# A change to a kernel

A Trainium2 kernel in Tile for eight cores. Each change is traced through the code before it is run; then its result is given, and at the end why.

## The inputs

From the reference program:

~~~python
D_MODEL = 2048
BATCH = 1
SEQ = 256
DEPTH = 2
N_EVEN = (DEPTH + 1) // 2
N_ODD = DEPTH // 2
DN_ALPHA = (2.0 * DEPTH) ** 0.25
DN_BETA = (8.0 * DEPTH) ** -0.25
LN_EPS = 1e-5
CS_BLOCK = 128
POOL_WIDTH = D_MODEL // 2
POOL_WINDOWS = (2, 4, 8, 16)
POOL_GROUPS = len(POOL_WINDOWS)
POOL_GROUP_DIM = POOL_WIDTH // POOL_GROUPS
SB_HEADS = 8
SB_HEAD_DIM = (D_MODEL - POOL_WIDTH) // SB_HEADS
SB_WIDTH = SB_HEADS * SB_HEAD_DIM
SB_BLOCK = 128
EVEN_IN = POOL_WIDTH + 3 * SB_WIDTH
EVEN_MIX = POOL_WIDTH + SB_WIDTH
SGU_WIDTH = D_MODEL
SGU_GROUPS = 8
SGU_GROUP_DIM = SGU_WIDTH // SGU_GROUPS
SGU_CHUNK = 128
ODD_IN = 2 * SGU_WIDTH
FFN_DIM = 5632
N_EXPERTS = 8
TOP_K = 2
EXPERT_DIM = 1408
kernel_name = 'hybrid_pool_stickbreak_sgu_moe_deepnorm'
_first_inputs = setup_float32
_narrow_inputs = setup_float32
~~~

The reference program's inputs, by name, type and shape, before any split over the cores:

~~~text
x: bfloat16 [1, 256, 2048]
even_w_in: bfloat16 [1, 2048, 4096]
even_pool_w: bfloat16 [1, 4, 256, 256]
even_pool_scale: bfloat16 [1, 1024]
even_w_out: bfloat16 [1, 2048, 2048]
even_ln1_g: bfloat16 [1, 2048]
even_ln1_b: bfloat16 [1, 2048]
even_ffn_w_gu: bfloat16 [1, 2048, 11264]
even_ffn_w_down: bfloat16 [1, 5632, 2048]
even_ln2_g: bfloat16 [1, 2048]
even_ln2_b: bfloat16 [1, 2048]
odd_w_in: bfloat16 [1, 2048, 4096]
odd_sgu_ln_g: bfloat16 [1, 2048]
odd_sgu_ln_b: bfloat16 [1, 2048]
odd_sgu_w: bfloat16 [1, 8, 128, 128]
odd_sgu_b: bfloat16 [1, 8, 128]
odd_w_out: bfloat16 [1, 2048, 2048]
odd_ln1_g: bfloat16 [1, 2048]
odd_ln1_b: bfloat16 [1, 2048]
odd_router: bfloat16 [1, 2048, 8]
odd_moe_w_gu: bfloat16 [1, 8, 2048, 2816]
odd_moe_w_down: bfloat16 [1, 8, 1408, 2048]
odd_ln2_g: bfloat16 [1, 2048]
odd_ln2_b: bfloat16 [1, 2048]
~~~

## The kernel

This version passes the check below. Parts that the changes do not touch are left out, as marked.

~~~python
import math
import numpy as np
from concourse import mybir
import concourse.bass as bass
BF = mybir.dt.bfloat16
F32 = mybir.dt.float32
I32 = mybir.dt.int32
ACT = mybir.ActivationFunctionType
ALU = mybir.AluOpType
AX = mybir.AxisListType
G8 = [list(range(8))]
ALPHA = 4.0 ** 0.25
EPS = 1e-5
NEG = -30000.0
A8 = ("core_a", "core_b", "hbm")
def input_shard_spec():
    return {
        "even_pool_w": (None, ("core_a", "core_b"), None, "hbm"),
        "even_pool_scale": (None, A8),
        "odd_sgu_ln_g": (None, A8),
        "odd_sgu_ln_b": (None, A8),
        "odd_sgu_w": (None, A8, None, None),
        "odd_sgu_b": (None, A8, None),
        "odd_moe_w_gu": (None, A8, None, None),
        "odd_moe_w_down": (None, A8, None, None),
    }
# ... lines 27 to 55 left out
def kernel(tc, ins, outs):
    nc = tc.nc
    V, S, P, T = nc.vector, nc.scalar, nc.gpsimd, nc.tensor
# ... lines 59 to 65 left out
    es = ExitStack()
    cpool = es.enter_context(tc.sbuf_pool(name="const", bufs=1))
    wa = es.enter_context(tc.sbuf_pool(name="wa", bufs=1))
    wb = es.enter_context(tc.sbuf_pool(name="wb", bufs=11))
    ap_ = es.enter_context(tc.sbuf_pool(name="acts", bufs=1))
# ... lines 71 to 73 left out
    def WA(name, n, off):
        return wa.tile([128, 16, n], BF, name=name, offset=off)
    def WB(name):
        return wb.tile([128, 2048], BF, name=name, tag="wb")
    SYNC, NOSYNC = mybir.DependencyClass.Sync, mybir.DependencyClass.NoSync
    def after(i, j, cls=NOSYNC):
        tc.add_manual_dep(i.ins, j.ins.name, mybir.DependencyInfo(cls, mybir.DependencyReason.DATA), reason="order")
    chain, pend = [], []
    DEPTH = 2.35
    hold = {"md"}
    def wload(us, out, in_, key=None):
        pend.append((us, out, in_, key))
    def emit(ev=None):
        us, out, in_, key = pend.pop(0)
        i = nc.sync.dma_start(out=out() if callable(out) else out, in_=in_)
        if us < .35:
            if chain:
                after(i, chain[-1][0])
            return 0
        if ev is not None:
            after(i, ev, SYNC)
        acc = 0.0
# ... lines 96 to 104 left out
    def loads(us, ev=None):
        while us > 0 and pend and pend[0][3] not in hold:
            us -= emit(ev)
            ev = None
    def need(key):
        while any(p[3] == key for p in pend):
            emit()
    x = ins["x"][0]
    cb = cpool.tile([128, 528], BF, name="cb")
    nc.scalar.dma_start(out=cb[:], in_=cb_d[:, :])
# ... lines 115 to 118 left out
    nc.sync.dma_start(out=xt1[:], in_=x[128:256, :])
    win = ins["even_w_in"][0].rearrange("(c p) f -> p c f", p=128)
    wqk = []
    for i in range(4):
# ... lines 123 to 127 left out
    cf = cpool.tile([128, 1088], F32, name="cf")
# ... lines 129 to 137 left out
    band = cpool.tile([128, 2, 256], BF, name="band")
    nc.sync.dma_start(out=band[:], in_=band_d[bass.ds(pid, 1)].rearrange("a p h t -> (a p) h t"))
    poolw = cpool.tile([128, 2, 128], BF, name="poolw")
    nc.sync.dma_start(out=poolw[:], in_=ins["even_pool_w"][0, 0].rearrange("(j p) d -> p j d", p=128))
    vrow = cpool.tile([128, 128], BF, name="vrow")
    prow = cpool.tile([16, 128], BF, name="prow")
    lnk = ("even_ln1", "even_ln2", "odd_ln1", "odd_ln2")
    for q, k in enumerate(lnk):
        for e, sfx in enumerate("gb"):
            nc.sync.dma_start(out=vrow[(2 * q + e) * 16:(2 * q + e + 1) * 16, :], in_=ins[f"{k}_{sfx}"][0].rearrange("(c p) -> c p", p=128))
    nc.sync.dma_start(out=prow[0:1, :], in_=ins["even_pool_scale"][0:1, :])
    brow = ap_.tile([128, 256], BF, name="brow", tag="brow")
    brz = ap_.tile([128, 512], BF, name="brz", tag="brz")
    wo = [WB("wo0"), WB("wo1")]
    nc.sync.dma_start(out=wo[0][:], in_=ins["even_w_out"][0, bass.ds(pid * 128, 128), :])
    nc.sync.dma_start(out=wo[1][:], in_=ins["even_w_out"][0, bass.ds(pid * 128 + 1024, 128), :])
    xo = WB("xo")
    for h in range(2):
        nc.sync.dma_start(out=xo[h * 16:(h + 1) * 16, :], in_=x[bass.ds(pid * 16 + h * 128, 16), :])
    gusrc = ins["even_ffn_w_gu"][0].rearrange("(c p) f -> p c f", p=128)
    fgu = []
    for g in range(2):
        t = WA(f"fgu{g}", 704, g * 22528)
        for c in range(0, 16, 4):
            for u in range(2):
                wload(1.09, t[:, c:c + 4, u * 352:(u + 1) * 352], gusrc[:, c:c + 4, bass.ds(pid * 704 + u * 5632 + g * 352, 352)])
        fgu.append(t)
    FJ = [(g, o, m) for g in range(2) for o, m in ((0, 128), (128, 128), (256, 96))]
    fd = [None] * 6
    lazy = {}
    def lz(key, mk, idx):
        def f():
            if key not in lazy:
                lazy[key] = mk()
            return idx(lazy[key])
        return f
    for j, (g, o, m) in enumerate(FJ):
        wload(1.59, lz(f"fd{j}", lambda j=j: WB(f"fd{j}"), lambda t, m=m: t[0:m, :]), ins["even_ffn_w_down"][0, bass.ds(pid * 704 + g * 352 + o, m), :], "fd")
    oh = cpool.tile([128, 8], F32, name="oh")
    wload(.1, oh[:], oh_d[bass.ds(pid, 1)].rearrange("a p e -> (a p) e"), "sm")
    rw = cpool.tile([128, 16, 8], BF, name="rw")
    wload(.9, rw[:], ins["odd_router"][0].rearrange("(c p) e -> p c e", p=128), "sm")
    sg = cpool.tile([128, 256], BF, name="sg")
    sb_ = cpool.tile([128, 256], BF, name="sb_")
    wload(.2, sg[:], ins["odd_sgu_ln_g"][0:1, :].broadcast_to([128, 256]), "sm")
    wload(.2, sb_[:], ins["odd_sgu_ln_b"][0:1, :].broadcast_to([128, 256]), "sm")
    sbs = cpool.tile([128, 128], BF, name="sbs")
    wload(.2, sbs[:], ins["odd_sgu_b"][0, 0:1, :].broadcast_to([128, 128]), "sm")
    sw = cpool.tile([128, 128], BF, name="sw")
    wload(.2, sw[:], ins["odd_sgu_w"][0, 0], "sm")
    mkbl = lambda: ap_.tile([8, 768], BF, name="bl", tag="g0")
    wload(.1, lz("bl", mkbl, lambda t: t[:, 0:256]), ins["odd_ln1_b"][0].rearrange("(r f) -> r f", r=8), "sm")
    wload(.1, lz("bl", mkbl, lambda t: t[0:4, 256:768]), ins["odd_ln2_b"][0].rearrange("(r f) -> r f", r=4), "sm")
    osrc = ins["odd_w_in"][0].rearrange("(c p) f -> p c f", p=128)
    for i in range(4):
        for u in range(2):
            wload(.8, lz(f"wodd{i}", lambda i=i: WB(f"wodd{i}"), lambda t, u=u: t[:].rearrange("p (c f) -> p c f", c=4)[:, :, u * 256:(u + 1) * 256]),
                  osrc[:, 4 * i:4 * i + 4, bass.ds(pid * 256 + u * 2048, 256)], "odd")
    def wodo_load(j):
        wload(1.59, lz(f"wodo{j}", lambda j=j: WB(f"wodo{j}"), lambda t: t[:]), ins["odd_w_out"][0, bass.ds(pid * 256 + j * 128, 128), :], f"odo{j}")
    wodo_load(0)
    MG = [(0, 256, 45056, 53248), (256, 256, 61440, 69632), (512, 256, 0, 8192), (1024, 384, 77824, 32768), (768, 256, 16384, 24576)]
    msrc = ins["odd_moe_w_gu"][0, 0].rearrange("(c p) f -> p c f", p=128)
    for f0, n, o0, o1 in MG:
        if f0 == 256:
            wodo_load(1)
        for c in range(0, 16, 4):
            for u in range(2):
                wload(.8 * n / 256, lz(f"mgu{f0}_{u}", lambda f0=f0, n=n, u=u, o=(o0, o1)[u]: WA(f"mgu{f0}_{u}", n, o), lambda t, c=c: t[:, c:c + 4, :]),
                      msrc[:, c:c + 4, u * 1408 + f0:u * 1408 + f0 + n], f"mgu{f0}")
    MJ = [(f0, f0 // 128 + k, k) for f0, n, _, _ in MG for k in range(n // 128)]
    for q in range(2):
        for j in range(11):
            cs_ = slice(q * 1024, (q + 1) * 1024)
            wload(.8, lz(f"md{j}", lambda j=j: WB(f"md{j}"), lambda t, cs_=cs_: t[:, cs_]), ins["odd_moe_w_down"][0, 0, j * 128:(j + 1) * 128, cs_], "md")
    loads(6.5)
    flip = [0]
    def evac(out, in_):
        flip[0] ^= 1
        if flip[0]:
            return V.tensor_copy(out=out, in_=in_)
        return S.activation(out, in_, ACT.Copy)
    epst = cpool.tile([128, 1], F32, name="epst")
    V.memset(epst[:], EPS)
    nhalf = cpool.tile([128, 1], F32, name="nhalf")
    V.memset(nhalf[:], -0.5)
    one_c = cpool.tile([128, 1], F32, name="one_c")
    V.memset(one_c[:], 1.0)
    one1 = cpool.tile([1, 1], F32, name="one1")
    V.memset(one1[:], 1.0)
    LNEXP, SILU, GELU = "natural_log_exp_and_others", "silu_and_others", "gelu_apprx_tanh_and_others"
    def preload(name, prev=None, sync=None):
        i = S.preload_act_table_set(name)
        if prev is not None:
            after(i, prev)
        if sync is not None:
            after(i, sync, SYNC)
        return i
    def exchange(h, dst, src, **kw):
        with tc.collective(replica_groups=G8, shared_outs=[dst], sems=1, stream=f"s{h}") as cc:
            cc.remote_dma_broadcast_einops(dst, src, remote_sem=cc.sems[0], **kw)
            trig = cc.last_trigger
            cc.wait_inc(cc.sems[0], 16, acquire=[dst])
        return trig
    def rs(h, part, recv):
        return exchange(h, recv, part, rearrange="R (S a) f -> S (R a) f", sizes={"a": 16})
    def ag(h, dst, src):
        return exchange(h, dst, src, repeat="R p f -> S p R f")
    def bc_tok(ap):
        return ap.unsqueeze(1).broadcast_to([128, 16, 16])
    def bc_ch(ap):
        return ap.unsqueeze(2).broadcast_to([128, 16, 16])
    def bc2(ap, n):
        return ap.unsqueeze(1).broadcast_to([128, 16, n])
    def stats(xr, sq, nm, n, wide=False, st=None):
        if st is None:
            st = ap_.tile([128, 4 * n if wide else 2 * n], F32, name=f"st{nm}", tag=f"st{nm[1:]}w" if wide else f"st{nm[1:]}")
        for s_, t in enumerate((xr, sq)):
            if wide:
                o = st[:].rearrange("p (s h b a) -> p s h b a", s=2, b=2, a=16)[:, s_, :, 0, :]
                V.tensor_reduce(out=o, in_=t.rearrange("p c (h a) -> p h a c", a=16), axis=AX.X, op=ALU.add)
            else:
                V.tensor_reduce(out=st[:, s_ * n:(s_ + 1) * n], in_=t.rearrange("p c a -> p a c"), axis=AX.X, op=ALU.add)
        return st
    def colstats(st, xr, nm, n, dep=None, wide=False, add=None):
        pst = psm.tile([128, n + 4], F32, name=f"pst{nm}", tag="sm")
        rows = 128 if wide else n
        if wide:
            H = n // 16
            sv = st[:].rearrange("p (s h b a) -> p s h b a", s=2, h=H, b=2)
            if add is not None:
                av = add[:].rearrange("p (s h b a) -> p s h b a", s=2, h=H, b=2)
                for b_ in range(2):
                    V.tensor_tensor(out=sv[:, :, :, b_, :], in0=sv[:, :, :, 0, :], in1=av[:, :, :, 0, :], op=ALU.add) if b_ == 0 else V.tensor_copy(out=sv[:, :, :, 1, :], in_=sv[:, :, :, 0, :])
            else:
                V.tensor_copy(out=sv[:, :, :, 1, :], in_=sv[:, :, :, 0, :])
            for q in range(4):
# ... lines 275 to 283 left out
        k = ap_.tile([128, 8], F32, name=f"ks{nm}", tag=f"ks{nm[1:]}")
        V.tensor_copy(out=k[0:rows, 0:3], in_=pst[0:rows, n:n + 3])
        V.scalar_tensor_tensor(out=k[0:rows, 3:4], in0=k[0:rows, 0:1], scalar=k[0:rows, 1:2], in1=epst[0:rows, :], op0=ALU.mult, op1=ALU.add)
        ie = V.tensor_scalar(out=k[0:rows, 4:5], in0=k[0:rows, 2:3], scalar1=k[0:rows, 3:4], scalar2=EPS, op0=ALU.add, op1=ALU.max)
        ip = P.tensor_tensor(out=k[0:rows, 5:6], in0=k[0:rows, 4:5], in1=nhalf[0:rows, :], op=ALU.pow)
        if dep is not None:
            after(ip, dep)
        ix = V.tensor_tensor(out=xr, in0=xr, in1=bc2(pst[:, 0:n], n), op=ALU.subtract)
        after(ix, ie)
        return k, k[0:rows, 5:6], k[0:rows, 4:5]
    def run(gen):
        while True:
            try:
                next(gen)
            except StopIteration as e:
                return e.value
    class Norm:
        def __init__(self, nm, lk, own_in, own_out):
            self.nm, self.lk, self.own_in, self.own = nm, lk, own_in, own_out
            self.hall = [None, None]
            self.gk, self.bk = vt[:, 32 * lk:32 * lk + 16], vt[:, 32 * lk + 16:32 * lk + 32]
        def front(self, h, recv, wide=False):
            nm = f"{self.nm}{h}"
            xr = ap_.tile([128, 16, 16], F32, name=f"xr{nm}", tag=f"xr{h}")
            sq = ap_.tile([128, 16, 16], F32, name=f"sq{nm}", tag=f"sq{h}")
            px = psm.tile([128, 16, 16], F32, name=f"px{nm}", tag="sm")
            for c in range(16):
                T.matmul(px[:, c, :], lhsT=recv[:, c * 128:(c + 1) * 128], rhs=sel, start=True, stop=True)
            V.scalar_tensor_tensor(out=xr[:], in0=self.own_in[:, h], scalar=ALPHA, in1=px[:], op0=ALU.mult, op1=ALU.add)
            S.activation(sq[:], xr[:], ACT.Square)
            return xr, stats(xr[:], sq[:], nm, 16, wide)
        def replicate(self, h, rc):
            return self.repl2(h, self.repl1(h, rc))
        def repl1(self, h, rc):
            dg = ap_.tile([16, 16], F32, name=f"dg{self.nm}{h}", tag=f"dg{h}")
            V.tensor_scalar(out=dg[:], in0=id32[0:16, 0:16], scalar1=rc, scalar2=None, op0=ALU.mult)
            return dg
        def repl2(self, h, dg):
            pr = psm.tile([128, 16], F32, name=f"pr{self.nm}{h}", tag="sm")
            T.matmul(pr[:], lhsT=ones[0:16, :], rhs=dg[:], start=True, stop=True)
            return pr
        def dmajor(self, h, recv, quota, dep=None):
            nm = self.nm
            xr, st = self.front(h, recv)
            yield
            k, rc, ve = yield from colstats(st, xr[:], f"{nm}{h}", 16, dep)
            V.tensor_tensor(out=xr[:], in0=xr[:], in1=bc_ch(self.gk), op=ALU.mult)
            yield
            pr = self.replicate(h, rc)
            V.tensor_tensor(out=xr[:], in0=xr[:], in1=bc_tok(pr[:]), op=ALU.mult)
            obf = ap_.tile([128, 16, 16], BF, name=f"obf{nm}{h}", tag=f"obf{h}")
            V.tensor_tensor(out=obf[:], in0=xr[:], in1=bc_ch(self.bk), op=ALU.add)
            hall = ap_.tile([128, 8, 16, 16], BF, name=f"hall{nm}{h}", tag=f"hall{h}")
            iob = ag(h, hall[:].rearrange("p r c a -> p r (c a)"), obf[:].rearrange("p c a -> p (c a)"))
            loads(quota, iob)
            V.tensor_tensor(out=self.own[:, h], in0=xr[:], in1=bc_ch(self.bk), op=ALU.add)
            self.hall[h] = hall
            yield
        def routed(self, h, recv, quota, dep=None, rdy=None):
            nm = self.nm
            xr, st = self.front(h, recv, True)
            yield
            k, rc, ve = yield from colstats(st, xr[:], f"{nm}{h}", 16, dep, True)
            xb = ap_.tile([128, 4, 2, 2, 16], BF, name=f"xb{nm}{h}", tag=f"obf{h}")
            xrv = xr[:].rearrange("p (q b k) a -> p q b k a", q=4, b=2)
            gkv = self.gk.rearrange("p (q b k) -> p q b k", q=4, b=2)
            for kk in range(2):
                V.tensor_tensor(out=xb[:, :, kk], in0=xrv[:, :, :, kk, :], in1=gkv[:, :, :, kk].unsqueeze(3).broadcast_to([128, 4, 2, 16]), op=ALU.mult)
            yield
            pl = psm.tile([16, 8], F32, name=f"pl{h}", tag="sm")
            for c in range(16):
                T.matmul(pl[:], lhsT=xb[:, c // 4, c % 2, c // 2 % 2, :], rhs=rw[:, c, :], start=c == 0, stop=c == 15)
            pf = psm.tile([128, 256], F32, name=f"pf{nm}{h}", tag="sm")
            for kk in range(2):
                for q in range(4):
                    T.matmul(pf[32 * q:32 * q + 32, kk * 128:(kk + 1) * 128], lhsT=xb[:, q, kk].rearrange("p b a -> p (b a)"), rhs=ident, start=True, stop=True)
            tm = ap_.tile([128, 256], BF, name=f"tm{nm}{h}", tag=f"m{h}")
            lg = ap_.tile([16, 40], F32, name=f"lg{h}")
            V.scalar_tensor_tensor(out=lg[:, 0:8], in0=pl[:], scalar=rc[0:16], in1=bw[:], op0=ALU.mult, op1=ALU.add)
            V.max(out=lg[:, 8:16], in_=lg[:, 0:8])
            V.tensor_scalar(out=lg[:, 16:17], in0=lg[:, 8:9], scalar1=lg[:, 9:10], scalar2=None, op0=ALU.subtract)
            self.tanh = S.activation(lg[:, 17:18], lg[:, 16:17], ACT.Tanh, scale=0.5)
            V.scalar_tensor_tensor(out=tm[:], in0=pf[:], scalar=rc, in1=brow[:], op0=ALU.mult, op1=ALU.add)
            V.tensor_scalar(out=lg[:, 18:19], in0=lg[:, 17:18], scalar1=-0.5, scalar2=0.5, op0=ALU.mult, op1=ALU.add)
            V.tensor_scalar(out=lg[:, 32:40], in0=lg[:, 0:8], scalar1=lg[:, 8:9], scalar2=lg[:, 17:18], op0=ALU.is_equal, op1=ALU.mult)
            V.tensor_scalar(out=lg[:, 24:32], in0=lg[:, 0:8], scalar1=lg[:, 9:10], scalar2=lg[:, 18:19], op0=ALU.is_ge, op1=ALU.mult)
            gt = ap_.tile([16, 8], F32, name=f"gt8{h}")
            V.tensor_tensor(out=gt[:], in0=lg[:, 24:32], in1=lg[:, 32:40], op=ALU.add)
            all_ = ap_.tile([128, 2064], BF, name=f"htm{nm}{h}", tag=f"hall{h}")
            with tc.collective(replica_groups=G8, shared_outs=[all_[:]], sems=1, stream=f"s{h}") as cc:
                if rdy is not None:
                    for sg_ in cc.barrier_signals:
                        tc.add_manual_dep(sg_, rdy.ins.name, mybir.DependencyInfo(NOSYNC, mybir.DependencyReason.DATA), reason="order")
                n = 0
                n += cc.remote_dma_broadcast_einops(all_[:, 0:2048].rearrange("p (r f) -> p r f", r=8), tm[:].rearrange_multi_partition("(r a) f -> r a f", r=8), remote_sem=cc.sems[0], repeat="R r a f -> S (R a) r f")
                itm = cc.last_trigger
                n += cc.remote_dma_broadcast_einops(all_[:, 2048:2064].bitcast(F32), gt[:], remote_sem=cc.sems[0], repeat="R a f -> S (R a) f")
                self.sent = cc.last_trigger
                cc.wait_inc(cc.sems[0], n, acquire=[all_[:]])
            self.hall[h] = all_
            if h:
                hold.clear()
            if quota:
                loads(quota, itm)
            V.tensor_tensor(out=xr[:], in0=xr[:], in1=bc_ch(self.gk), op=ALU.mult)
            yield
            dg = self.repl1(h, rc[0:16])
            yield
            pr = self.repl2(h, dg)
            V.tensor_tensor(out=xr[:], in0=xr[:], in1=bc_tok(pr[:]), op=ALU.mult)
            V.tensor_tensor(out=self.own[:, h], in0=xr[:], in1=bc_ch(self.bk), op=ALU.add)
            yield
    preload(LNEXP)
    xT = [ap_.tile([128, 16, 128], BF, name=f"xT{h}", tag=f"hc{h}") for h in range(2)]
    for h, xt in enumerate((xt0, xt1)):
        for b in range(2):
            pt = pbig.tile([128, 8, 128], BF, name=f"pt{h}{b}", tag="big")
            for c in range(8):
                T.transpose(pt[:, c, :], xt[:, (b * 8 + c) * 128:(b * 8 + c + 1) * 128], ident)
            evac(xT[h][:, b * 8:(b + 1) * 8, :], pt[:])
    qk = ap_.tile([128, 2, 256], BF, name="qk", tag="u0")
    pqs = [[(psm if j else pmm).tile([128, 128], F32, name=f"pq{j}{h}", tag="sm" if j else "mm") for h in range(2)] for j in range(2)]
    pvs = [pbig.tile([128, 128], F32, name=f"pv{h}", tag="big") for h in range(2)]
# ... lines 407 to 416 left out
    vv = ap_.tile([128, 2, 128], BF, name="vv", tag="x1")
    for h in range(2):
        evac(vv[:, h, :], pvs[h][:])
    zz = psm.tile([128, 384], F32, name="zz", tag="sm")
    T.matmul(zz[:, 0:256], lhsT=qk[:, 1, 0:128], rhs=qk[:, 0, :], start=True, stop=True)
    T.matmul(zz[:, 256:384], lhsT=qk[:, 1, 128:256], rhs=qk[:, 0, 128:256], start=True, stop=True)
    zs = ap_.tile([128, 384], F32, name="zs", tag="g0")
    V.scalar_tensor_tensor(out=zs[:], in0=zz[:], scalar=1.0 / math.sqrt(128.0), in1=amask, op0=ALU.mult, op1=ALU.add)
    sp = ap_.tile([128, 384], F32, name="sp", tag="g1")
    ex = ap_.tile([128, 384], F32, name="ex", tag="oneg")
# ... lines 427 to 429 left out
    V.scalar_tensor_tensor(out=sp[:], in0=zs[:], scalar=0.0, in1=ex[:], op0=ALU.max, op1=ALU.add)
    ss = psm.tile([128, 384], F32, name="ss", tag="sm")
# ... lines 432 to 435 left out
    V.tensor_tensor(out=zs[:], in0=zs[:], in1=ss[:], op=ALU.subtract)
    aa = ap_.tile([128, 384], BF, name="aa", tag="x0")
    ilast = S.activation(aa[:], zs[:], ACT.Exp)
    pp = ap_.tile([128, 2, 256], BF, name="pp", tag="u1")
    for h in range(2):
        ppp = pbig.tile([128, 256], F32, name=f"ppp{h}", tag="big")
# ... lines 442 to 444 left out
    mixT = ap_.tile([128, 2, 256], BF, name="mixT", tag="m1")
    dT = ap_.tile([128, 2, 256], BF, name="dT", tag="m0")
    pd = psm.tile([128, 2, 256], F32, name="pd", tag="sm")
    for j in range(2):
        T.matmul(pd[:, j, 0:128], lhsT=pp[:, 0, j * 128:(j + 1) * 128], rhs=band[:, 0, 0:128], start=True, stop=True)
        T.matmul(pd[:, j, 128:256], lhsT=pp[:, 0, j * 128:(j + 1) * 128], rhs=band[:, 0, 128:256], start=True, stop=False)
        T.matmul(pd[:, j, 128:256], lhsT=pp[:, 1, j * 128:(j + 1) * 128], rhs=band[:, 1, 128:256], start=False, stop=True)
    V.tensor_copy(out=dT[:], in_=pd[:])
    vt = cpool.tile([128, 129], F32, name="vt")
    pvt = psm.tile([128, 130], BF, name="pvt", tag="sm")
    T.transpose(pvt[:, 0:128], vrow[:], ident)
    T.transpose(pvt[:, 128:129], prow[0:1, :], ident[0:1, 0:1])
    V.tensor_copy(out=vt[:], in_=pvt[:, 0:129])
    py = pmm.tile([128, 256], F32, name="py", tag="mm")
    for j in range(2):
        T.matmul(py[:], lhsT=poolw[:, j, :], rhs=dT[:, j, :], start=j == 0, stop=j == 1)
    V.tensor_scalar(out=mixT[:, 0, :], in0=py[:], scalar1=vt[:, 128:129], scalar2=None, op0=ALU.mult)
    pov = pmm.tile([128, 256], F32, name="pov", tag="mm")
    T.matmul(pov[:, 0:128], lhsT=vv[:, 0, :], rhs=aa[:, 0:128], start=True, stop=True)
    T.matmul(pov[:, 128:256], lhsT=vv[:, 0, :], rhs=aa[:, 128:256], start=True, stop=False)
    T.matmul(pov[:, 128:256], lhsT=vv[:, 1, :], rhs=aa[:, 256:384], start=False, stop=True)
    V.tensor_copy(out=mixT[:, 1, :], in_=pov[:])
    vtb = cpool.tile([128, 16, 16], BF, name="vtb")
    P.tensor_copy(out=vtb[:], in_=bc_ch(vt[:, 80:96]))
    own = ap_.tile([128, 2, 16, 16], F32, name="own")
    po = psm.tile([128, 16, 32], BF, name="po", tag="sm")
    for c in range(16):
        T.transpose(po[:, c, :], xo[0:32, c * 128:(c + 1) * 128], ident[0:32, 0:32])
    for h in range(2):
        V.tensor_copy(out=own[:, h], in_=po[:, :, h * 16:(h + 1) * 16])
    def out_proj(h, lhs_list, rhs_list, nm, quota, hook=None):
        part = ap_.tile([128, 2064], BF, name=f"part{nm}{h}", tag=f"part{h}")
        n = len(lhs_list)
        pb = [pbig.tile([128, 512], F32, name=f"pb{nm}{h}{q}", tag="big") for q in range(4)]
        for i in range(n):
            for q in range(4):
                T.matmul(pb[q][:], lhsT=lhs_list[i], rhs=rhs_list[i][:, q * 512:(q + 1) * 512], start=i == 0, stop=i == n - 1)
            if i == 0 and hook:
                hook()
        for q in range(4):
            evac(part[:, q * 512:(q + 1) * 512], pb[q][:])
        recv = ap_.tile([128, 2048], BF, name=f"recv{nm}{h}", tag=f"recv{h}")
        iev = rs(h, part[:, 0:2048], recv[:])
        if quota:
            loads(quota, iev)
        return recv
    ownB = ap_.tile([128, 2, 16, 16], F32, name="ownB")
    na = Norm("a", 0, own, ownB)
    nb = Norm("b", 1, ownB, own)
    nn = Norm("c", 2, own, ownB)
    es.enter_context(tc.manual_schedule(engines={mybir.EngineType.PE, mybir.EngineType.DVE}))
    recvs = [out_proj(h, [mixT[:, j, h * 128:(h + 1) * 128] for j in range(2)], wo, "a", (2.1, 2.1)[h]) for h in range(2)]
    pre = preload(SILU, prev=ilast)
    for _ in na.dmajor(0, recvs[0], 5.4):
        pass
    la1 = na.dmajor(1, recvs[1], 24)
    next(la1)
    next(la1)
    next(la1)
    actT = ap_.tile([128, 11, 256], BF, name="actT", tag="actT")
    def gu(h, j, hook=None):
        g, o, m = FJ[j]
        pg = pmm.tile([128, 2, 128], F32, name=f"pgf{h}{j}", tag="mm")
        for u in range(2):
            for c in range(16):
                T.matmul(pg[0:m, u, :], lhsT=fgu[g][:, c, u * 352 + o:u * 352 + o + m], rhs=na.hall[h][:, :, c, :], start=c == 0, stop=c == 15)
        if hook:
            hook()
        sl = ap_.tile([128, 128], F32, name=f"slf{h}{j}", tag=f"u{j % 2}")
        isl = S.activation(sl[0:m, :], pg[0:m, 0, :], ACT.Silu)
        after(isl, pre)
        V.tensor_tensor(out=actT[0:m, j, h * 128:(h + 1) * 128], in0=sl[0:m, :], in1=pg[0:m, 1, :], op=ALU.mult)
        return isl
    def fdown(h):
        need("fd")
        return out_proj(h, [actT[0:FJ[j][2], j, h * 128:(h + 1) * 128] for j in range(6)], [lazy[f"fd{j}"][0:FJ[j][2]] for j in range(6)], "b", (9, 2.4)[h])
    def wou(c):
        return lazy[f"wodd{c // 4}"][:, (c % 4) * 512:(c % 4) * 512 + 512]
    pus, vgs, balls, uTs = {}, {}, {}, {}
    def warm(n):
        pw_ = pbig.tile([128, 512], F32, name="pwarm", tag="big")
        for _ in range(n):
            T.matmul(pw_[:], lhsT=ident, rhs=lazy["wodd0"][:, 0:512], start=True, stop=True)
    def sgu_copy(h):
        hc = ap_.tile([128, 16, 128], BF, name=f"hc{h}", tag=f"hc{h}")
        for q in range(4):
            o = hc[:, 4 * q:4 * q + 4].rearrange("p c (r a) -> p c r a", a=16)
            i = nb.hall[h][:, :, 4 * q:4 * q + 4].rearrange("p r c a -> p c r a")
            if q == 3:
                S.activation(o, i, ACT.Copy)
            else:
                V.tensor_copy(out=o, in_=i)
        return hc
    def sgu_u(h, j):
        if j == 0:
            pus[h] = pmm.tile([128, 2, 128], F32, name=f"pu{h}", tag="mm")
        for c in range(16):
            T.matmul(pus[h][:, j, :], lhsT=wou(c)[:, j * 128:(j + 1) * 128], rhs=nb.hall[h][:, :, c, :], start=c == 0, stop=c == 15)
        if j == 1:
            uTs[h] = ap_.tile([128, 2, 128], F32, name=f"uT{h}", tag=f"u{h}")
            i = S.activation(uTs[h][:], pus[h][:], ACT.Gelu_apprx_tanh)
            after(i, pre)
            return i
    def sgu_v(h, hc):
        pvv = pmm.tile([128, 256], F32, name=f"pvv{h}", tag="mm")
        for c in range(16):
            T.matmul(pvv[:], lhsT=hc[:, c, :], rhs=wou(c)[:, 256:512], start=c == 0, stop=c == 15)
        vg = ap_.tile([128, 256], F32, name=f"vg{h}", tag=f"g{h}")
        after(S.activation(vg[:], pvv[:], ACT.Gelu_apprx_tanh), pre)
        vgs[h] = vg
    def sgu_v2(h):
        vg = vgs[h]
        bst = ap_.tile([128, 6], F32, name=f"bst{h}")
        V.bn_stats(out=bst[:], in_=vg[:])
        ball = ap_.tile([128, 8, 6], F32, name=f"ball{h}")
        ibs = ag(h, ball[:], bst[:])
        loads((2.4, .8)[h], ibs)
        iv = V.tensor_tensor(out=vg[:], in0=vg[:], in1=sg[:], op=ALU.mult)
        balls[h] = ball
        return iv
    mvs = {}
    def sgu_mixa(h):
        ball = balls[h]
        mv = ap_.tile([128, 2], F32, name=f"mv{h}")
        V.bn_aggr(out=mv[:], in_=ball[:].rearrange("p r f -> p (r f)"))
        rst2 = ap_.tile([128, 1], F32, name=f"rst2{h}")
        V.tensor_scalar(out=rst2[:], in0=mv[:, 1:2], scalar1=EPS, scalar2=None, op0=ALU.add)
        ip = P.tensor_tensor(out=rst2[:], in0=rst2[:], in1=nhalf[:], op=ALU.pow)
        mvs[h] = mv, rst2
        return ip
    def sgu_mixb(h):
        vg = vgs[h]
        mv, rst2 = mvs[h]
        V.tensor_scalar(out=mv[:, 1:2], in0=mv[:, 0:1], scalar1=rst2[:], scalar2=-1.0, op0=ALU.mult, op1=ALU.mult)
        cc_ = ap_.tile([128, 256], F32, name=f"cc{h}", tag=f"m{h}")
        V.scalar_tensor_tensor(out=cc_[:], in0=sg[:], scalar=mv[:, 1:2], in1=sb_[:], op0=ALU.mult, op1=ALU.add)
        vln = ap_.tile([128, 256], BF, name=f"vln{h}", tag=f"vln{h}")
        V.scalar_tensor_tensor(out=vln[:], in0=vg[:], scalar=rst2[:], in1=cc_[:], op0=ALU.mult, op1=ALU.add)
        pm = psm.tile([128, 2, 128], F32, name=f"pm{h}", tag="sm")
        for j in range(2):
            T.matmul(pm[:, j, :], lhsT=vln[:, j * 128:(j + 1) * 128], rhs=wT[:], start=True, stop=True)
        return pm
    def sgu_mixc(h, pm):
        uT = uTs[h]
        tmp = ap_.tile([128, 2, 128], F32, name=f"mt{h}", tag=f"m{h}")
        V.tensor_tensor(out=tmp[:], in0=pm[:], in1=sbs[:].unsqueeze(1).broadcast_to([128, 2, 128]), op=ALU.add)
        mx = ap_.tile([128, 2, 128], BF, name=f"mx{h}", tag=f"x{h}")
        V.tensor_tensor(out=mx[:], in0=tmp[:], in1=uT[:], op=ALU.mult)
        return mx
    def sgu_out(h, mx, hook=None):
        return out_proj(h, [mx[:, j, :] for j in range(2)], [lazy["wodo0"], lazy["wodo1"]], "c", 2.4, hook)
    gu(0, 0, lambda: next(la1))
    for j in range(1, 6):
        gu(0, j)
    lb0 = nb.dmajor(0, fdown(0), 8)
    s84 = ap_.tile([8, 256], BF, name="s84", tag="x0")
    s8, s4 = s84[:, 0:128], s84[0:4, 128:256]
    P.tensor_copy(out=s8.rearrange("p (r a) -> p r a", r=8), in_=ident[0:8, 0:8].unsqueeze(2).broadcast_to([8, 8, 16]))
    for h in range(2):
        P.tensor_copy(out=s4[:, h * 64:h * 64 + 64].rearrange("p (r a) -> p r a", r=4), in_=ident[0:4, 0:4].unsqueeze(2).broadcast_to([4, 4, 16]))
    gu(1, 0)
    gu(1, 1)
    next(lb0)
    gu(1, 2)
    next(lb0)
    next(lb0)
    gu(1, 3, lambda: next(lb0))
    gu(1, 4)
    need("sm")
    pw = psm.tile([128, 128], BF, name="pw", tag="sm")
    T.transpose(pw[:], sw[:], ident)
    wT = ap_.tile([128, 128], BF, name="wT")
    V.tensor_tensor(out=wT[:], in0=pw[:], in1=trile, op=ALU.mult)
    pbw = psm.tile([16, 8], F32, name="pbw", tag="sm")
    for c in range(16):
        T.matmul(pbw[:], lhsT=vtb[:, c, :], rhs=rw[:, c, :], start=c == 0, stop=c == 15)
    pbr = psm.tile([128, 256], F32, name="pbr", tag="sm")
    T.matmul(pbr[:], lhsT=s8, rhs=lazy["bl"][:, 0:256], start=True, stop=True)
    V.tensor_copy(out=brow[:], in_=pbr[:])
    pbz = psm.tile([128, 512], F32, name="pbz", tag="sm")
    T.matmul(pbz[:], lhsT=s4, rhs=lazy["bl"][0:4, 256:768], start=True, stop=True)
    S.activation(brz[:], pbz[:], ACT.Copy)
    bw = cpool.tile([16, 8], F32, name="bw")
    V.tensor_copy(out=bw[:], in_=pbw[:])
    need("odd")
    hc = sgu_copy(0)
    isl = gu(1, 5)
    r1 = fdown(1)
    sgu_u(0, 0)
    pre = preload(GELU, prev=isl)
    sgu_v(0, hc)
    lb1 = nb.dmajor(1, r1, 3.2)
    next(lb1)
    next(lb1)
    iv = sgu_v2(0)
    next(lb1)
    sgu_u(0, 1)
    warm(3)
    next(lb1)
    warm(7)
    sgu_mixa(0)
    pm = sgu_mixb(0)
    hc = sgu_copy(1)
    mx = sgu_mixc(0, pm)
    need("odo1")
    sgu_v(1, hc)
    iv = sgu_v2(1)
    r0 = sgu_out(0, mx)
    ipw = sgu_mixa(1)
    sgu_u(1, 0)
    sgu_u(1, 1)
    pgm = [pmm.tile([128, 2, 128], F32, name=f"pgm{j}", tag="mm") for j in range(2)]
    sls = [ap_.tile([128, 128], F32, name=f"slm{j}") for j in range(2)]
    for j in range(2):
        V.memset(pgm[j][:], 0.0)
        P.memset(sls[j][:], 0.0)
    warm(6)
    lc0 = nn.routed(0, r0, 1.1, iv, ipw)
    pm = sgu_mixb(1)
    next(lc0)
    warm(4)
    next(lc0)
    mx = sgu_mixc(1, pm)
    next(lc0)
    r1 = sgu_out(1, mx, lambda: next(lc0))
    pre = preload(SILU, prev=nn.tanh)
    lc1 = nn.routed(1, r1, 99)
    gates = []
    oneg = ap_.tile([128, 2, 256], BF, name="oneg", tag="oneg")
    ohT = ap_.tile([128, 2, 2, 128], BF, name="ohT", tag="ohT")
    actF = actT
    actT = ap_.tile([128, 11, 256], BF, name="actT2", tag="actT")
    cnt0 = ap_.tile([128, 1], F32, name="cntz")
    R = {}
    def route(h):
        htm = nn.hall[h]
        jk = ap_.tile([128, 8], F32, name=f"jk{h}")
        gt = ap_.tile([128, 1], F32, name=f"gt{h}")
        V.tensor_tensor(out=jk[:], in0=htm[:, 2048:2064].bitcast(F32), in1=oh[:], op=ALU.mult)
        V.tensor_reduce(out=gt[:], in_=jk[:], axis=AX.X, op=ALU.add)
        mkb = ap_.tile([128, 1], BF, name=f"mkb{h}")
        mk = ap_.tile([128, 1], F32, name=f"mk{h}")
        V.tensor_scalar(out=mkb[:], in0=gt[:], scalar1=0.0, scalar2=None, op0=ALU.is_gt)
        V.tensor_scalar(out=mk[:], in0=gt[:], scalar1=0.0, scalar2=None, op0=ALU.is_gt)
        R["mk", h] = (htm, gt, mkb, mk)
    def route2(h):
        htm, gt, mkb, mk = R["mk", h]
        pp_ = psm.tile([128, 2], F32, name=f"ppos{h}", tag="sm")
        T.matmul(pp_[:, 0:1], lhsT=trilt, rhs=mkb[:], start=True, stop=True)
        T.matmul(pp_[:, 1:2], lhsT=ones_b, rhs=mkb[:], start=True, stop=True)
        pos = ap_.tile([128, 2], F32, name=f"pos{h}")
        V.tensor_copy(out=pos[:], in_=pp_[:])
        cnt = ap_.tile([1, 4], I32, name=f"cnt{h}")
        V.tensor_scalar(out=cnt[:, 0:1], in0=pos[0:1, 1:2], scalar1=48.0, scalar2=None, op0=ALU.max)
        onel = ap_.tile([128, 128], BF, name=f"onel{h}", tag=f"x{h}")
        V.tensor_scalar(out=onel[:], in0=iota[:, 0:128], scalar1=pos[:, 0:1], scalar2=mk[:], op0=ALU.is_equal, op1=ALU.mult)
        if h == 0:
            V.tensor_copy(out=cnt[:, 1:2], in_=pos[0:1, 1:2])
            V.tensor_copy(out=cnt0[:], in_=pos[:, 1:2])
            R["off"] = V.value_load(cnt[0:1, 1:2], min_val=0, max_val=128)
        else:
            c2 = ap_.tile([1, 1], F32, name="c2")
            V.tensor_tensor(out=c2[:], in0=pos[0:1, 1:2], in1=cnt0[0:1, :], op=ALU.add)
            V.tensor_scalar(out=c2[:], in0=c2[:], scalar1=128.5, scalar2=511.0, op0=ALU.is_ge, op1=ALU.mult)
            V.tensor_scalar(out=cnt[:, 1:2], in0=c2[:], scalar1=1.0, scalar2=None, op0=ALU.add)
        R[h] = (htm, gt, mk, pos, cnt, onel)
        gates.append(gt)
    def gather(h):
        htm, gt, mk, pos, cnt, onel = R[h]
        hg = ap_.tile([128, 16, 128], BF, name=f"hg{h}", tag=f"hc{h}")
        for q in range(4):
            pgt = pbig.tile([128, 4, 128], F32, name=f"pgt{h}{q}", tag="big")
            for k in range(4):
                c = q * 4 + k
                T.matmul(pgt[:, k, :], lhsT=htm[:, c * 128:(c + 1) * 128], rhs=onel[:], start=True, stop=True)
            evac(hg[:, q * 4:q * 4 + 4, :], pgt[:])
        regs = {}
        for nm, eng in (("T", T), ("S", S)):
            n = eng.value_load(cnt[0:1, 0:1], min_val=48, max_val=128)
            r0 = eng.shape_register(h)
            eng.move_shape([r0], [[(1, n)]])
            regs[nm] = r0
        R["hg", h], R["regs", h] = hg, regs
    def onehots(h):
        htm, gt, mk, pos, cnt, onel = R[h]
        if h == 0:
            V.tensor_scalar(out=oneg[:, 0, :], in0=iota, scalar1=pos[:, 0:1], scalar2=mk[:], op0=ALU.is_equal, op1=ALU.mult)
        else:
            V.tensor_tensor(out=pos[:, 0:1], in0=pos[:, 0:1], in1=cnt0[:], op=ALU.add)
            V.tensor_scalar(out=oneg[:, 1, :], in0=iota, scalar1=pos[:, 0:1], scalar2=mk[:], op0=ALU.is_equal, op1=ALU.mult)
            bregs = {}
            for nm, eng in (("T", T), ("S", S), ("V", V)):
                n = eng.value_load(cnt[0:1, 1:2], min_val=1, max_val=512)
                r0 = eng.shape_register(2)
                eng.move_shape([r0], [[(1, n)]])
                bregs[nm] = r0
            R["bregs"] = bregs
    def onehotsT(h):
        pot = psm.tile([128, 2, 128], BF, name=f"pot{h}", tag="sm")
        for b in range(2):
            T.transpose(pot[:, b, :], oneg[:, h, b * 128:(b + 1) * 128], ident)
        V.tensor_copy(out=ohT[:, :, h, :], in_=pot[:])
    def mgu_block(h, t, hook=None):
        f0, j, kk = MJ[t]
        need(f"mgu{f0}")
        pg, hg, regs = pgm[t % 2], R["hg", h], R["regs", h]
        for u in range(2):
            for c in range(16):
                T.matmul(pg[:, u, :].shape_from_register(regs["T"]), lhsT=lazy[f"mgu{f0}_{u}"][:, c, kk * 128:(kk + 1) * 128],
                         rhs=hg[:, c, :].shape_from_register(regs["T"]), start=c == 0, stop=c == 15)
        if hook:
            hook()
        sl = sls[t % 2]
        isl = S.activation(sl[:].shape_from_register(regs["S"]), pg[:, 0, :].shape_from_register(regs["S"]), ACT.Silu)
        after(isl, pre)
        o = actT[:, j, 0:128] if h == 0 else actT[:, j, bass.ds(R["off"], 128)]
        V.tensor_tensor(out=o, in0=sl[:], in1=pg[:, 1, :], op=ALU.mult)
    im = P.memset(actT[:, :, 128:256], 0.0)
    after(im, nn.sent)
    warm(12)
    route(0)
    route2(0)
    gather(0)
    next(lc1)
    mgu_block(0, 0)
    mgu_block(0, 1, lambda: next(lc1))
    mgu_block(0, 2, lambda: next(lc1))
    mgu_block(0, 3, lambda: next(lc1))
    for t in range(4, 8):
        mgu_block(0, t)
    route(1)
    mgu_block(0, 8, lambda: route2(1))
    gather(1)
    mgu_block(0, 9)
    mgu_block(0, 10)
    mgu_block(1, 0)
    onehots(0)
    onehots(1)
    bregs = R["bregs"]
    mgu_block(1, 1)
    next(lc0)
    next(lc1)
    mgu_block(1, 2)
    onehotsT(0)
    next(lc0)
    mgu_block(1, 3)
    onehotsT(1)
    next(lc1)
    y1 = ap_.tile([128, 2048], BF, name="y1", tag="hall1")
    im = P.memset(y1[:], 0.0)
    for t in range(4, 11):
        mgu_block(1, t)
    y0 = ap_.tile([128, 2048], BF, name="y0", tag="hall0")
    rB, sB, vB = bregs["T"], bregs["S"], bregs["V"]
    parts = [ap_.tile([128, 2064], BF, name=f"partd{h}", tag=f"part{h}") for h in range(2)]
    recvs = [ap_.tile([128, 2048], BF, name=f"recvd{h}", tag=f"recv{h}") for h in range(2)]
    need("md")
    md = [lazy[f"md{j}"] for j in range(11)]
    def down(q):
        cs = slice(q * 512, (q + 1) * 512)
        pd0 = pbig.tile([128, 512], F32, name=f"pd0{q}", tag="big")
# ... lines 806 to 808 left out
        pd1 = pbig.tile([128, 512], F32, name=f"pd1{q}", tag="big")
# ... lines 810 to 815 left out
    def scatter(q):
        cs = slice(q * 512, (q + 1) * 512)
        for h in range(2):
            pb = (pmm if h else psm).tile([128, 512], F32, name=f"pbs{h}{q}", tag="mm" if h else "sm")
# ... lines 820 to 835 left out
    xr = ap_.tile([128, 16, 32], F32, name="xrz", tag="hc0")
    sq = ap_.tile([128, 16, 32], F32, name="sqz", tag="hc1")
    sts = []
    for d in range(2):
        sl = slice(d * 8, (d + 1) * 8)
        px = psm.tile([128, 8, 2, 16], F32, name=f"pxz{d}", tag="sm")
# ... lines 842 to 848 left out
    xb = ap_.tile([128, 2, 2, 4, 2, 16], BF, name="xbz", tag="actT")
# ... lines 850 to 853 left out
    tm = ap_.tile([128, 512], BF, name="tmz", tag="m0")
    pf = pbig.tile([128, 512], F32, name="pfz", tag="big")
# ... lines 856 to 858 left out
    V.scalar_tensor_tensor(out=tm[:], in0=pf[:], scalar=rc, in1=brz[:], op0=ALU.mult, op1=ALU.add)
    for h in range(2):
        og = ap_.tile([128, 2048], BF, name=f"og{h}", tag=f"hall{h}")
        with tc.collective(replica_groups=G8, shared_outs=[og[:]], sems=1, stream=f"s{h}") as cc:
            n = 0
            n += cc.remote_dma_broadcast_einops(og[:].rearrange("p (q f) -> p q f", q=4), tm[64 * h:64 * h + 64, :].rearrange_multi_partition("(q a) f -> q a f", q=4), remote_sem=cc.sems[0], repeat="R q a f -> S (R a) q f")
            cc.wait_inc(cc.sems[0], n, acquire=[og[:]])
        (nc.scalar if h else nc.sync).dma_start(out=outs[0][0, h * 128:(h + 1) * 128, :], in_=og[:])
    es.close()
~~~

## The check

Each version is built for the chip and then run in the instruction-level simulator with its race detector on. The run must end, and the outputs must be finite and agree with the reference within bounds. A version can fail by a data race, a semaphore race, a deadlock, NaN or inf, wrong values, a read of memory that it has not written, or a refusal by the build. The simulator fills memory that was never written with NaN and refuses most reads of bytes that still belong to an earlier tile. Tile gives a tile its slot at its first write; tiles of one tag take their slots in the order in which the code first writes them, while other ready work may be reordered; a deadlock over slots is found when the kernel is built. The race detector takes semaphore waits and drains, with what follows from them, as order. Queue order serves between TensorE's matmuls and transposes, except in the row-tile case below; on another engine it does not order a compute instruction's write after an earlier compute instruction's read, whatever the distance. It also counts as data races, when nothing orders them, two engines on one PSUM bank and 32-partition quadrant, reads included; two matmuls from different row tiles of one tiling mode into one bank and quadrant; and two Pool instructions in which different Q7 cores both read or both write the same 16 partitions, the cores being counted from each operand's start partition. A wait on an engine's compute instruction covers its earlier compute instructions. Most reads of SBUF or PSUM bytes last written under another tensor's name are refused, padding included.

## Change 1, to the kernel above

~~~diff
--- before.py
+++ after.py
@@ -233,16 +233,21 @@
         if sync is not None:
             after(i, sync, SYNC)
         return i
-    def exchange(h, dst, src, **kw):
+    def ready_after(cc, rdy):
+        if rdy is not None:
+            for sg_ in cc.barrier_signals:
+                tc.add_manual_dep(sg_, rdy.ins.name, mybir.DependencyInfo(NOSYNC, mybir.DependencyReason.DATA), reason="order")
+    def exchange(h, dst, src, rdy=None, **kw):
         with tc.collective(replica_groups=G8, shared_outs=[dst], sems=1, stream=f"s{h}") as cc:
+            ready_after(cc, rdy)
             cc.remote_dma_broadcast_einops(dst, src, remote_sem=cc.sems[0], **kw)
             trig = cc.last_trigger
             cc.wait_inc(cc.sems[0], 16, acquire=[dst])
         return trig
     def rs(h, part, recv):
         return exchange(h, recv, part, rearrange="R (S a) f -> S (R a) f", sizes={"a": 16})
-    def ag(h, dst, src):
-        return exchange(h, dst, src, repeat="R p f -> S p R f")
+    def ag(h, dst, src, rdy=None):
+        return exchange(h, dst, src, rdy, repeat="R p f -> S p R f")
     def bc_tok(ap):
         return ap.unsqueeze(1).broadcast_to([128, 16, 16])
     def bc_ch(ap):
@@ -371,9 +376,7 @@
             V.tensor_tensor(out=gt[:], in0=lg[:, 24:32], in1=lg[:, 32:40], op=ALU.add)
             all_ = ap_.tile([128, 2064], BF, name=f"htm{nm}{h}", tag=f"hall{h}")
             with tc.collective(replica_groups=G8, shared_outs=[all_[:]], sems=1, stream=f"s{h}") as cc:
-                if rdy is not None:
-                    for sg_ in cc.barrier_signals:
-                        tc.add_manual_dep(sg_, rdy.ins.name, mybir.DependencyInfo(NOSYNC, mybir.DependencyReason.DATA), reason="order")
+                ready_after(cc, rdy)
                 n = 0
                 n += cc.remote_dma_broadcast_einops(all_[:, 0:2048].rearrange("p (r f) -> p r f", r=8), tm[:].rearrange_multi_partition("(r a) f -> r a f", r=8), remote_sem=cc.sems[0], repeat="R r a f -> S (R a) r f")
                 itm = cc.last_trigger
@@ -472,6 +475,7 @@
         T.transpose(po[:, c, :], xo[0:32, c * 128:(c + 1) * 128], ident[0:32, 0:32])
     for h in range(2):
         V.tensor_copy(out=own[:, h], in_=po[:, :, h * 16:(h + 1) * 16])
+    rst = {}
     def out_proj(h, lhs_list, rhs_list, nm, quota, hook=None):
         part = ap_.tile([128, 2064], BF, name=f"part{nm}{h}", tag=f"part{h}")
         n = len(lhs_list)
@@ -485,6 +489,7 @@
             evac(part[:, q * 512:(q + 1) * 512], pb[q][:])
         recv = ap_.tile([128, 2048], BF, name=f"recv{nm}{h}", tag=f"recv{h}")
         iev = rs(h, part[:, 0:2048], recv[:])
+        rst[nm, h] = iev
         if quota:
             loads(quota, iev)
         return recv
@@ -552,16 +557,16 @@
         vg = ap_.tile([128, 256], F32, name=f"vg{h}", tag=f"g{h}")
         after(S.activation(vg[:], pvv[:], ACT.Gelu_apprx_tanh), pre)
         vgs[h] = vg
-    def sgu_v2(h):
+    def sgu_v2(h, rdy=None):
         vg = vgs[h]
         bst = ap_.tile([128, 6], F32, name=f"bst{h}")
         V.bn_stats(out=bst[:], in_=vg[:])
         ball = ap_.tile([128, 8, 6], F32, name=f"ball{h}")
-        ibs = ag(h, ball[:], bst[:])
+        ibs = ag(h, ball[:], bst[:], rdy)
         loads((2.4, .8)[h], ibs)
-        iv = V.tensor_tensor(out=vg[:], in0=vg[:], in1=sg[:], op=ALU.mult)
+        P.tensor_tensor(out=vg[:], in0=vg[:], in1=sg[:], op=ALU.mult)
         balls[h] = ball
-        return iv
+        return ibs
     mvs = {}
     def sgu_mixa(h):
         ball = balls[h]
@@ -618,55 +623,54 @@
     pbw = psm.tile([16, 8], F32, name="pbw", tag="sm")
     for c in range(16):
         T.matmul(pbw[:], lhsT=vtb[:, c, :], rhs=rw[:, c, :], start=c == 0, stop=c == 15)
+    bw = cpool.tile([16, 8], F32, name="bw")
+    V.tensor_copy(out=bw[:], in_=pbw[:])
+    need("odd")
+    hc = sgu_copy(0)
+    isl = gu(1, 5)
+    r1 = fdown(1)
+    pre = preload(GELU, prev=isl)
+    sgu_v(0, hc)
+    iv = sgu_v2(0)
+    sgu_u(0, 0)
+    sgu_u(0, 1)
+    lb1 = nb.dmajor(1, r1, 2.4, iv)
+    next(lb1)
+    sgu_mixa(0)
+    warm(3)
+    next(lb1)
     pbr = psm.tile([128, 256], F32, name="pbr", tag="sm")
     T.matmul(pbr[:], lhsT=s8, rhs=lazy["bl"][:, 0:256], start=True, stop=True)
     V.tensor_copy(out=brow[:], in_=pbr[:])
     pbz = psm.tile([128, 512], F32, name="pbz", tag="sm")
     T.matmul(pbz[:], lhsT=s4, rhs=lazy["bl"][0:4, 256:768], start=True, stop=True)
     S.activation(brz[:], pbz[:], ACT.Copy)
-    bw = cpool.tile([16, 8], F32, name="bw")
-    V.tensor_copy(out=bw[:], in_=pbw[:])
-    need("odd")
-    hc = sgu_copy(0)
-    isl = gu(1, 5)
-    r1 = fdown(1)
-    sgu_u(0, 0)
-    pre = preload(GELU, prev=isl)
-    sgu_v(0, hc)
-    lb1 = nb.dmajor(1, r1, 3.2)
     next(lb1)
+    pm = sgu_mixb(0)
+    warm(4)
     next(lb1)
-    iv = sgu_v2(0)
-    next(lb1)
-    sgu_u(0, 1)
-    warm(3)
-    next(lb1)
-    warm(7)
-    sgu_mixa(0)
-    pm = sgu_mixb(0)
-    hc = sgu_copy(1)
     mx = sgu_mixc(0, pm)
     need("odo1")
+    r0 = sgu_out(0, mx)
+    hc = sgu_copy(1)
     sgu_v(1, hc)
-    iv = sgu_v2(1)
-    r0 = sgu_out(0, mx)
-    ipw = sgu_mixa(1)
+    iv = sgu_v2(1, rst["c", 0])
     sgu_u(1, 0)
     sgu_u(1, 1)
+    lc0 = nn.routed(0, r0, 2.4, iv)
+    next(lc0)
+    sgu_mixa(1)
+    next(lc0)
+    next(lc0)
+    pm = sgu_mixb(1)
+    next(lc0)
+    mx = sgu_mixc(1, pm)
+    r1 = sgu_out(1, mx)
     pgm = [pmm.tile([128, 2, 128], F32, name=f"pgm{j}", tag="mm") for j in range(2)]
     sls = [ap_.tile([128, 128], F32, name=f"slm{j}") for j in range(2)]
     for j in range(2):
         V.memset(pgm[j][:], 0.0)
         P.memset(sls[j][:], 0.0)
-    warm(6)
-    lc0 = nn.routed(0, r0, 1.1, iv, ipw)
-    pm = sgu_mixb(1)
-    next(lc0)
-    warm(4)
-    next(lc0)
-    mx = sgu_mixc(1, pm)
-    next(lc0)
-    r1 = sgu_out(1, mx, lambda: next(lc0))
     pre = preload(SILU, prev=nn.tanh)
     lc1 = nn.routed(1, r1, 99)
     gates = []
@@ -761,7 +765,6 @@
         V.tensor_tensor(out=o, in0=sl[:], in1=pg[:, 1, :], op=ALU.mult)
     im = P.memset(actT[:, :, 128:256], 0.0)
     after(im, nn.sent)
-    warm(12)
     route(0)
     route2(0)
     gather(0)
~~~

### Trace

1. The hunks in order.
   - `ready_after` factors out the ready-signal edges; `exchange` and `ag` gain `rdy`.
   - `routed` calls `ready_after`.
   - `rst` records the trigger of each `out_proj` exchange.
   - `sgu_v2` takes `rdy`, moves the `vg *= sg` product to Pool, and returns the trigger `ibs`.
   - The main sequence is reordered: `bw` goes first, and `sgu_v(0, hc)` and `sgu_v2(0)` go before `lb1`. The `pbr`/`pbz` block (tag `sm`, reading `lazy["bl"]`) moves behind the second `next(lb1)`. `sgu_out(0)` goes before `sgu_copy(1)`, and `lc0` is stepped four times before `sgu_out(1)`. The `pgm` memsets come later, and some `warm` calls go.
   - `warm(12)` is removed.

2. Helpers. `ready_after` has the same loop as the removed lines. `exchange(h, recv, part, rearrange=...)` leaves `rdy=None`, and `ag` passes it positionally into the fourth slot. The bindings are right.

3. Pool product: `P.tensor_tensor(out=vg[:], in0=vg[:], in1=sg[:])`. All three operands are in SBUF, starting at partition 0, so the Trainium skill's ban on GpSimd touching PSUM is not met. Each Q7 core stays on its own 16 partitions. `bn_stats` reads `vg` on VectorE beforehand and `sgu_mixb` reads it afterwards; Tile tracks both as tile dependencies. This place is closed.

4. Generator counts. `lb0` is stepped four times in the untouched code, and its fourth step sets `hall[0]`. The new `lb1` steps are one, one after `warm(3)`, one after `brz`, and one after `warm(4)`: four, so `nb.hall[1]` is set before `sgu_copy(1)`. `lc0` gets four steps, then two late ones: six, as before. `nn.tanh` is set in the fourth, before `preload(SILU, prev=nn.tanh)`. The counts agree.

5. Weight loads. `need("odd")` still precedes `sgu_copy(0)`, and `need("odo1")` still precedes `sgu_out(0, mx)`. `lazy["wodd0"]` exists for `warm(3)`. Removing `warm(12)` only ends the reads of `wodd0` earlier. Changed quotas shift only when loads are emitted.

6. New ready edge. `sgu_v2(1, rst["c", 0])` puts `ball1`'s signals behind the trigger of the `c0` exchange. That trigger needs `part` of `sgu_out(0)`, which comes from `mx` of half 0 and nothing of `ball1`. This edge makes no cycle.

7. Moved block and its buffer. `lazy["bl"]` is made by `mkbl = lambda: ap_.tile([8, 768], BF, name="bl", tag="g0")`, and the pool is `name="acts", bufs=1`. Other tiles with tag `g0` are `zs`, long finished, and `vg` of half 0: `vg = ap_.tile([128, 256], F32, name=f"vg{h}", tag=f"g{h}")`. So `bl` and `vg0` share a single slot. `bl` is written by the two `sm` loads, at the latest at `need("sm")`. That precedes `sgu_v(0, hc)`, so `bl` takes the slot first.

8. When does `bl` give up that slot? Its last readers are `T.matmul(pbr[:], lhsT=s8, rhs=lazy["bl"][:, 0:256], ...)` and `T.matmul(pbz[:], lhsT=s4, rhs=lazy["bl"][0:4, 256:768], ...)`. Before the change both stood ahead of `sgu_v(0, hc)` on TensorE. Now they follow `sgu_v(0)`, `sgu_v2(0)`, `sgu_u(0, *)` and two steps of `lb1`. The first write of `vg0` is `S.activation(vg[:], pvv[:], ACT.Gelu_apprx_tanh)`, so this activation must wait for both matmuls.

9. Can the matmuls run without that activation? PE and DVE are under `tc.manual_schedule(engines={PE, DVE})`, so their instructions keep the order of the code.
   - DVE order: `V.bn_stats(out=bst[:], in_=vg[:])`; then, in the first `lb1` step, `V.scalar_tensor_tensor(out=xr[:], ... in1=px[:])` and the two reductions of `stats`; then `bn_aggr`; then the copy of `pbr` into `brow`.
   - `bn_stats` needs `vg0`, so all later DVE work is held behind the activation of step 8.
   - PE order after `sgu_v(0)`: `sgu_u`, the `px` matmuls, `warm(3)`, whatever `colstats` issues up to its yield, `pbr`, `pbz`.

10. Does PE reach `pbz`? `colstats` is partly left out. Its statistics matmuls into `pst` take `st`, which DVE produces behind `bn_stats`. If they come before its yield, the loop is: `vg0` activation → `pbz` matmul → `pst` matmul (PE order) → `stats` on DVE → `bn_stats` → `vg0` activation. That is a cycle.

11. What if the yield came before those matmuls? `px` occupies an `sm` slot until the `xr` instruction reads it, and that instruction is behind `bn_stats`. `pbr` takes another slot until the `brow` copy, also behind `bn_stats`. `pbz` then needs a third `sm` slot. The pool lines are not printed, but `out_proj` holds four `big` tiles at once and `pgm` two `mm` tiles. Each pool tile pads to a bank and the Trainium skill gives eight banks per partition, so at most two are left for `sm`. `pbz` could not start either, and the cycle closes by this path too.

12. Could another schedule escape? ScalarE is not manually scheduled, but the activation lacks a slot, so reordering ScalarE frees nothing. Writing `vg0` before `bl` is impossible: tiles of one tag are first written in code order, and `bl` is already loaded. The old order was sound because `pbr`/`pbz` depended only on `s84`, `bl` and free banks, ahead of any reader of `vg0`.

13. Remaining places, briefly. `pm` of half 1 is held across `pl` and `pf`, but `pl` is released by the `lg` instruction, which needs no `pf`. `uT0` takes `u0` after the earlier SiLU scratch is finished. The `pgm` memsets need the `mm` slots of `pvv1` and `pu1`, which GELU activations free. Nothing there ranks above step 10.

14. Weighing. The `g0` slot cycle rests on printed tags, `bufs=1` and the manual PE and DVE orders, and holds under either placement of the unseen yield. It is met while the kernel is being scheduled, before any value or race can appear. The forecast is a deadlock over slots, reported at the build.

Verdict before the run: it deadlocks (chance of passing: 4 in 100).

### Result

The version deadlocked.

~~~text
concourse.bass_interp.DeadlockException: Deadlock detected!
Tile vg0_1282 (needed by I-1283, InstActivation from kernel.py::558) is waiting for a slot of tag 'g0' of pool 'acts' (bufs=1); all of that tag's slots are held by bl_653.
If the tiles on a line above must be live at the same time, raise bufs= for their tag or give some of them another tag.
Core 0, ins I-1285, InstBNStats from kernel.py::563 deadlocked waiting for instruction I-1283, InstActivation from kernel.py::558 to complete in instruction I-1285
Core 0, ins I-1289, InstRemoteDMABroadcastHostgenTriggerAnt from kernel.py::243 deadlocked waiting for instruction I-1285, InstBNStats from kernel.py::563 to complete in instruction I-1289
Core 0, ins I-1290, InstRemoteWaitInc from kernel.py::245 deadlocked waiting for instruction I-1289, InstRemoteDMABroadcastHostgenTriggerAnt from kernel.py::243 to complete in instruction I-1290
Core 0, ins I-1291, InstDMACopy from kernel.py::88 deadlocked waiting for instruction I-1289, InstRemoteDMABroadcastHostgenTriggerAnt from kernel.py::243 to complete in instruction I-1291
Core 0, ins I-1292, InstDMACopy from kernel.py::88 deadlocked waiting for instruction I-1291, InstDMACopy from kernel.py::88 to start in instruction I-1292
Core 0, ins I-1293, InstTensorTensor from kernel.py::567 deadlocked waiting for instruction I-1283, InstActivation from kernel.py::558 to complete in instruction I-1293
Core 0, ins I-1293, InstTensorTensor from kernel.py::567 deadlocked waiting for instruction I-1285, InstBNStats from kernel.py::563 to complete in instruction I-1293
Core 0, ins I-1348, InstTensorScalarPtr from kernel.py::317 deadlocked waiting for instruction I-1285, InstBNStats from kernel.py::563 to start in instruction I-1348
Core 0, ins I-1349, InstActivation from kernel.py::318 deadlocked waiting for instruction I-1348, InstTensorScalarPtr from kernel.py::317 to complete in instruction I-1349
Core 0, ins I-1351, InstTensorReduc
~~~

## Trying a fix

Steps 7 to 10 found this fault: `vg0` is the tile that the activation I-1283 lacks a `g0` slot for, `bl_653` holds it with `bufs=1`, and I-1285 is the `bn_stats` of step 9. The message is cut at `InstTensorReduc`. The repair can separate `bl` from `vg0`; tag `g1` serves, with `sp` finished and `vg1` later.

~~~diff
--- before.py
+++ after.py
@@ -186,5 +186,5 @@
     sw = cpool.tile([128, 128], BF, name="sw")
     wload(.2, sw[:], ins["odd_sgu_w"][0, 0], "sm")
-    mkbl = lambda: ap_.tile([8, 768], BF, name="bl", tag="g0")
+    mkbl = lambda: ap_.tile([8, 768], BF, name="bl", tag="g1")
     wload(.1, lz("bl", mkbl, lambda t: t[:, 0:256]), ins["odd_ln1_b"][0].rearrange("(r f) -> r f", r=8), "sm")
     wload(.1, lz("bl", mkbl, lambda t: t[0:4, 256:768]), ins["odd_ln2_b"][0].rearrange("(r f) -> r f", r=4), "sm")
~~~

`vg0` now waits only for `zs`. The `pbr` and `pbz` matmuls precede `sgu_v(1, hc)`, so `bl` leaves `g1` before `vg1` asks for it. `bl` and `sp` both take 1536 bytes per partition, so space does not grow. `s84` shares `x0` with `mx0`, but its reads also come first. The remaining risk is a fault that the deadlock hid, in the `sm` slots or the later exchanges; the counts printed speak against one. Chance of passing: 83 in 100.

The patched version passed the check.

The run confirms that no second fault hid behind the slot cycle; the patched version was not run on a chip. The patch cures the fault and keeps the whole change, but `vg1` now waits for the readers of `bl`. "`vg0` now waits only for `zs`" holds for the slot alone: its activation also needs the `pvv0` matmuls. That `sp` is finished, and that the printed counts clear the `sm` slots, rests on left-out lines.

## Why change 1 failed

The rule that decides the case is that a tile of a tag with `bufs=1` keeps the slot until its last use has run, and a later tile of that tag cannot be written before. It comes from the pool line and the message.

Before the change the `pbr` and `pbz` matmuls stood before `sgu_v(0, hc)`, ahead of every access to `vg0`. Which matmul closed the way back through the fixed PE order stays likely only, since `colstats` is partly left out.

On a chip. The build stops while the instructions are being ordered, so no program exists and nothing reaches a chip.

The trace in hindsight. Steps 7 to 9 decided it.

Step 1 errs in listing `sgu_v(0, hc)` among the calls that the change puts before `lb1`: it already stood before `lb1 = nb.dmajor(1, r1, 3.2)`, and of the two only `sgu_v2(0)` moved ahead.

Steps 10 and 11 rested on the left-out part of `colstats` and on unprinted PSUM pool sizes; step 11's limit of two `sm` banks was inferred. The runs settle that the cycle exists and goes through the shared tag, not which of the two return paths closed it. In the patched version the other reorderings, the Pool product and the new ready edge pass the check together; none was tested alone.

To carry over. When a change moves the last readers of a tile later, list the later tiles of its tag that need its slot, and check that none of those readers waits, through data, other slots or a fixed engine order, for the first write of such a tile.
